# A change to a kernel

A Trainium2 kernel in Tile for eight cores. Each change is traced through the code before it is run; then its result is given, and at the end why.

## The inputs

From the reference program:

~~~python
D_MODEL = 1024
BATCH = 1
SEQ = 256
DEPTH = 2
N_MIXERS = 2
WINDOWS = (128, 512, 2048)
DILATIONS = (1, 4, 16)
N_GROUPS = len(WINDOWS)
N_HEADS = 16
HEAD_DIM = D_MODEL // N_HEADS
ROPE_THETA = 10000.0
POOL_SIZES = (2, 4, 8, 16)
N_POOL_GROUPS = len(POOL_SIZES)
POOL_CH = D_MODEL // N_POOL_GROUPS
D_FF = ((8 * D_MODEL // 3 + 255) // 256) * 256
N_EXPERTS = 8
TOP_K = 2
D_FF_EXPERT = 7 * D_MODEL // 2
MOE_BLOCK = 256
RMS_EPS = 1e-6
MASK_VALUE = -1e30
kernel_name = 'hybrid_dilated_attn_pool_moe_trunk'
_drawn_inputs = setup_float32
def setup_float32(seed: int = 0) -> dict:
    key = jax.random.key(0)
    ks = jax.random.split(key, 16)
    n_even = (DEPTH + 1) // 2
    n_odd = DEPTH // 2
    f32 = jnp.float32
    def nrm(k, shape, fan_in):
        return jax.random.normal(k, shape, f32) * (fan_in ** -0.5)
    def gain(k, shape):
        return 1.0 + 0.1 * jax.random.normal(k, shape, f32)
    return {
        'x': jax.random.normal(ks[0], (BATCH, SEQ, D_MODEL), f32),
        'mix_norm': gain(ks[1], (DEPTH, D_MODEL)),
        'ffn_norm': gain(ks[2], (DEPTH, D_MODEL)),
        'attn_w_qkv': nrm(ks[3], (n_even, D_MODEL, N_GROUPS * 3 * D_MODEL), D_MODEL),
        'attn_w_o': nrm(ks[4], (n_even, D_MODEL, D_MODEL), D_MODEL),
        'pool_w': nrm(ks[5], (n_odd, N_POOL_GROUPS, POOL_CH, POOL_CH), POOL_CH),
        'pool_scale': gain(ks[6], (n_odd, D_MODEL)),
        'dense_w_gate': nrm(ks[7], (n_even, D_MODEL, D_FF), D_MODEL),
        'dense_w_up': nrm(ks[8], (n_even, D_MODEL, D_FF), D_MODEL),
        'dense_w_down': nrm(ks[9], (n_even, D_FF, D_MODEL), D_FF),
        'moe_router': nrm(ks[10], (n_odd, D_MODEL, N_EXPERTS), D_MODEL),
        'moe_w_gate': nrm(ks[11], (n_odd, N_EXPERTS, D_MODEL, D_FF_EXPERT), D_MODEL),
        'moe_w_up': nrm(ks[12], (n_odd, N_EXPERTS, D_MODEL, D_FF_EXPERT), D_MODEL),
        'moe_w_down': nrm(ks[13], (n_odd, N_EXPERTS, D_FF_EXPERT, D_MODEL), D_FF_EXPERT),
        'final_norm': gain(ks[14], (D_MODEL,)),
    }
def setup_float32(seed=0):
    import zlib
    import numpy as np
    out = dict(_drawn_inputs(seed))
    spreads = {}
    factors = {}
    for name, (base, spread) in spreads.items():
        noise = np.random.default_rng([zlib.crc32(name.encode()), seed]).standard_normal(out[name].shape)
        drawn = base * np.exp(spread * noise) if base else spread * noise
        out[name] = __import__('jax').numpy.asarray(drawn.astype(out[name].dtype))
    for name, factor in factors.items():
        out[name] = (out[name] * factor).astype(out[name].dtype)
    return out
def setup_inputs():
    return {k: jnp.asarray(v).astype(jnp.bfloat16) for k, v in setup_float32(0).items()}
~~~

## The kernel

This version passes the check below.

~~~python
import numpy as np
import ml_dtypes
import concourse.bass as bass
from concourse import mybir
from concourse.libnrt import CoreAddress, get_dma_mask_from_physical, logical_to_physical_core_id
BF = mybir.dt.bfloat16
F32 = mybir.dt.float32
ACTF = mybir.ActivationFunctionType
OP = mybir.AluOpType
CORES = ("core_a", "core_b", "hbm")
GROUP = [list(range(8))]
P = 128
SEQ = 256
EPS = 1e-6
CAP = 80
XTRA = 256 - CAP
XH = XTRA // 2
TL = 48
BIG = 1024.0
NEG = -1e30
POOLS = (2, 4, 8, 16)
def input_shard_spec():
    return {
        "attn_w_o": (None, CORES, None),
        "dense_w_gate": (None, None, CORES),
        "dense_w_up": (None, None, CORES),
        "dense_w_down": (None, CORES, None),
        "moe_w_gate": (None, CORES, None, None),
        "moe_w_up": (None, CORES, None, None),
        "moe_w_down": (None, CORES, None, None),
    }
def _tables():
    pool = np.zeros((8, TL, 4, 32), np.float32)
    for r in range(8):
        src = 32 * r - 16 + np.arange(TL)[:, None]
        dst = 32 * r + np.arange(32)[None, :]
        for g, w in enumerate(POOLS):
            cnt = np.minimum(dst + 1, w).astype(np.float32)
            a = ((src >= 0) & (src <= dst) & (dst - src < w)) / cnt
            pool[r, :, g] = a - (src == dst)
    pool = pool.reshape(8, TL, 128).astype(ml_dtypes.bfloat16)
    inv = 10000.0 ** (-np.arange(0, 64, 2, dtype=np.float32) / 64)
    ang = np.arange(SEQ, dtype=np.float32)[None, :] * inv[:, None]
    trig = np.concatenate([np.cos(ang), np.sin(ang)], axis=1).astype(np.float32)
    hi = trig.astype(ml_dtypes.bfloat16)
    lo = (trig - hi.astype(np.float32)).astype(ml_dtypes.bfloat16)
    return pool, np.concatenate([hi, lo], axis=0)
def kernel(tc, ins, outs):
    nc = tc.nc
    out = outs[0]
    tpool, ttrig = _tables()
    cpool = nc.inline_tensor(tpool, name="tabpool")
    ctrig = nc.inline_tensor(ttrig, name="tabtrig")
    def raw(a):
        return a.ins if hasattr(a, "ins") and not isinstance(a.ins, (list, tuple)) else a
    def dep(a, b):
        tc.add_manual_dep(
            raw(a), raw(b).name,
            mybir.DependencyInfo(mybir.DependencyClass.Sync, mybir.DependencyReason.DATA),
            reason="order",
        )
    with (
        tc.sbuf_pool(name="sb", bufs=1) as sb,
        tc.sbuf_pool(name="t4", bufs=3) as t4,
        tc.sbuf_pool(name="t6", bufs=2) as t6,
        tc.sbuf_pool(name="wstream", bufs=26) as wsp,
        tc.sbuf_pool(name="work", bufs=2) as wk,
        tc.psum_pool(name="ps1", bufs=6) as ps1,
        tc.psum_pool(name="psr", bufs=1) as psr,
    ):
        def one(shape, dt=F32):
            return ps1.tile(shape, dt, name="one")
        def warm(n, src):
            jt = one([P, 512])
            for _ in range(n):
                nc.tensor.matmul(jt[:], src[:, 0:P], src, start=True, stop=True)
        def w3(n):
            return wk.tile([P, 768], F32, name="w3", bufs=3)[:, 0:n]
        def b3(n):
            return wk.tile([P, 768], BF, name="b3", bufs=8)[:, 0:n]
        def half(nm):
            return sb.tile([P, SEQ], BF, name=nm)
        stream = []
        def load(dst, src, depth=5):
            d = nc.sync.dma_start(out=dst, in_=src)
            if depth and len(stream) >= depth:
                dep(d, stream[-depth])
            stream.append(d)
            return d
        nc.scalar.preload_act_table_set("natural_log_exp_and_others")
        wz = sb.tile([P, 512], BF, name="wz")
        nc.vector.memset(wz[:], 0.0)
        warm(6, wz[:])
        x_tok = t4.tile([P, 2, 1024], BF, name="t4")
        xsrc = ins["x"][0].rearrange("(b p) d -> p b d", p=P)
        nc.scalar.dma_start(out=x_tok[:, 0, :], in_=xsrc[:, 0, :])
        nc.scalar.dma_start(out=x_tok[:, 1, :], in_=xsrc[:, 1, :])
        vec = sb.tile([40, P], BF, name="vec")
        nc.sync.dma_start(out=vec[0:16, :], in_=ins["mix_norm"][:, :].rearrange("l (k p) -> (l k) p", p=P))
        trig = sb.tile([64, 512], BF, name="trig")
        nc.sync.dma_start(out=trig[:], in_=ctrig[:, :])
        pid = nc.sync.partition_id()
        wqkv = sb.tile([P, 9, 8, P], BF, name="big")
        wsrc = ins["attn_w_qkv"][0].rearrange("(k p) (u c) -> p k u c", p=P, u=9)
        k32 = sb.tile([P, 512], F32, name="k32")
        xl = sb.tile([TL, 1024], BF, name="xl")
        poolA = sb.tile([TL, 128], BF, name="poolA")
        rt8 = sb.tile([8, 1024], BF, name="rt8")
        psrow = sb.tile([1, 1024], BF, name="psrow")
        order = [0, 1, 3, 4, 6, 7, 2, 5, 8]
        for slot, u in enumerate(order):
            load(wqkv[:, slot], wsrc[:, :, u, bass.ds(pid * P, P)], depth=0)
            if slot == 4:
                load(vec[16:32, :], ins["ffn_norm"][:, :].rearrange("l (k p) -> (l k) p", p=P), depth=0)
                load(vec[32:40, :], ins["final_norm"][:].rearrange("(k p) -> k p", p=P), depth=0)
            if slot == 5:
                load(xl[0:16, :], ins["x"][0][bass.ds((pid * 32 + 240) % 256, 16), :], depth=0)
                load(xl[16:48, :], ins["x"][0][bass.ds(pid * 32, 32), :], depth=0)
            if slot == 6:
                load(poolA[:], cpool[bass.ds(pid, 1)].rearrange("o p c -> (o p) c"), depth=0)
                load(rt8[:], ins["moe_router"][0].rearrange("(k p) e -> k (p e)", p=P), depth=0)
            if slot == 7:
                load(psrow[:], ins["pool_scale"][0].unsqueeze(0), depth=0)
        def wchunk():
            return wsp.tile([P, 2048], BF, name="wch")
        wo = wchunk()[:, 0:1024]
        load(wo, ins["attn_w_o"][0])
        wgu = []
        for nm in ("dense_w_gate", "dense_w_up"):
            parts = []
            for kk in range(2):
                a = wchunk()[:, 0:1408].rearrange("p (k c) -> p k c", k=4)
                load(a, ins[nm][0].rearrange("(k p) c -> p k c", p=P)[:, 4 * kk:4 * kk + 4, :])
                parts.append(a)
            wgu.append(parts)
        wd01 = wchunk()[:].rearrange("p (k c) -> p k c", k=2)
        wd2 = wchunk()
        dsr = ins["dense_w_down"][0]
        load(wd01[:, 0], dsr[0:128])
        load(wd01[:, 1], dsr[128:256])
        load(wd2[0:96, 0:1024], dsr[256:352])
        wd = [wd01[:, 0, :], wd01[:, 1, :], wd2[:, 0:1024]]
        pw = wchunk()[:].rearrange("p (k c) -> p k c", k=8)
        psrc = ins["pool_w"][0].rearrange("g (k p) c -> p (g k) c", p=P)
        for q in range(2):
            load(pw[:, 4 * q:4 * q + 4], psrc[:, 4 * q:4 * q + 4])
        gsrc = ins["moe_w_gate"][0, 0].rearrange("(k p) f -> p k f", p=P)
        usrc = ins["moe_w_up"][0, 0].rearrange("(k p) f -> p k f", p=P)
        dsrc = ins["moe_w_down"][0, 0].rearrange("(j p) d -> p j d", p=P)
        NCH = 14
        gch, uch, dch = [], [], []
        for c in range(NCH):
            for lst, s in ((gch, gsrc), (uch, usrc)):
                a = wchunk()[:].rearrange("p (k c) -> p k c", k=8)
                for q0, q1 in ((0, 3), (3, 6), (6, 8)):
                    load(a[:, q0:q1], s[:, q0:q1, c * 256:(c + 1) * 256])
                lst.append(a)
        down_plan = [(c, 4, 0, 512) for c in range(0, 28, 4)]
        for n0 in (512, 768):
            down_plan += [(0, 8, n0, 256), (8, 8, n0, 256), (16, 8, n0, 256), (24, 4, n0, 256)]
        down_map = {}
        def load_down(i):
            c0, nj, n0, w = down_plan[i]
            v = wchunk()[:, 0:nj * w].rearrange("p (j d) -> p j d", j=nj)
            step = 1024 // w
            for q in range(0, nj, step):
                load(v[:, q:q + step], dsrc[:, c0 + q:c0 + q + step, n0:n0 + w])
            for j in range(nj):
                down_map[n0, c0 + j] = v[:, j, :]
        ones16 = sb.tile([P, P], BF, name="ones16")
        nc.gpsimd.memset(ones16[:], 1.0)
        ident_t = sb.tile([P, P], BF, name="ident")
        ident = ident_t[:]
        nc.gpsimd.affine_select(out=ident, in_=ones16[:], pattern=[[-1, P]], compare_op=OP.is_equal, fill=0.0, base=0, channel_multiplier=1)
        epst = sb.tile([P, 1], F32, name="epst")
        nc.gpsimd.memset(epst[:], EPS)
        rep64 = sb.tile([64, 4, 32], BF, name="rep64")
        for i in range(2):
            nc.gpsimd.tensor_copy(rep64[32 * i:32 * i + 32], ident_t[32 * i:32 * i + 32, 32 * i:32 * i + 32].unsqueeze(1).to_broadcast([32, 4, 32]))
        rot_t = sb.tile([P, 2, 2, 32], BF, name="rot")
        idv = ident.rearrange("p (h a c) -> p h a c", h=2, a=2)
        nc.gpsimd.tensor_scalar(out=rot_t[:, :, 0, :], in0=idv[:, :, 1, :], scalar1=-1.0, scalar2=None, op0=OP.mult)
        nc.gpsimd.tensor_copy(rot_t[:, :, 1, :], idv[:, :, 0, :])
        rot = rot_t[:].rearrange("p h a c -> p (h a c)")
        onesf = sb.tile([P, P], F32, name="onesf")
        nc.gpsimd.memset(onesf[:], 1.0)
        fp = t6.tile([P, 2, 8, 4, TL], BF, name="fp", bufs=1)
        nc.gpsimd.memset(fp[:, :, 0, :, 0:16], 0.0)
        iot = sb.tile([P, SEQ], F32, name="iot")
        nc.gpsimd.iota(iot[:], pattern=[[1, SEQ]], base=-int(BIG), channel_multiplier=0, allow_small_or_imprecise_dtypes=True)
        mask = sb.tile([P, 3, 2, P], BF, name="mask")
        nc.gpsimd.memset(mask[:], 0.0)
        nc.gpsimd.affine_select(out=mask[:, 0, 0, :], in_=mask[:, 0, 0, :], pattern=[[1, P]], compare_op=OP.is_ge, fill=NEG, base=0, channel_multiplier=-1)
        nc.gpsimd.affine_select(out=mask[:, :, 1, :], in_=mask[:, :, 1, :], pattern=[[0, 3], [-1, P]], compare_op=OP.is_ge, fill=NEG, base=0, channel_multiplier=1)
        tri_t = sb.tile([P, P], BF, name="tri")
        tri = tri_t[:]
        nc.gpsimd.affine_select(out=tri, in_=ones16[:], pattern=[[1, P]], compare_op=OP.is_gt, fill=0.0, base=0, channel_multiplier=-1)
        gv = sb.tile([P, 40], F32, name="gv")
        def gains(a, b):
            pv = one([P, b - a], BF)
            nc.tensor.transpose(pv[:], vec[a:b, :], ident[a:b, a:b])
            nc.vector.tensor_copy(gv[:, a:b], pv[:])
        gains(0, 16)
        def gb(i, n):
            return gv[:, 8 * i:8 * i + 8].unsqueeze(2).to_broadcast([P, 8, n])
        def rstd_from(ss, rows, cols, name):
            v = sb.tile([P, 2], F32, name=name + "v")
            nc.scalar.activation(v[0:rows, 0:cols], ss, ACTF.Ln, scale=1.0 / 1024, bias=epst[0:rows, :])
            r = sb.tile([P, 2], F32, name=name)
            rstd_from.last = nc.scalar.activation(r[0:rows, 0:cols], v[0:rows, 0:cols], ACTF.Exp, scale=-0.5)
            return r
        ss0 = sb.tile([P, 2], F32, name="ss0")
        ssp = sb.tile([P, 2], F32, name="ssp")
        xg = t4.tile([P, 8, SEQ], BF, name="t4")
        pxs = [one([P, 2, SEQ], BF) for _ in range(4)]
        for b in range(2):
            for k in range(8):
                nc.tensor.transpose(pxs[k // 2][:, k % 2, b * P:(b + 1) * P], x_tok[:, b, k * P:(k + 1) * P], ident)
        sqj = w3(512)
        nc.vector.scalar_tensor_tensor(out=sqj, in0=x_tok[:, 0, 0:512], scalar=1.0, in1=x_tok[:, 0, 0:512], op0=OP.mult, op1=OP.mult, accum_out=ssp[:, 0:1])
        nc.vector.scalar_tensor_tensor(out=sqj, in0=x_tok[:, 0, 512:1024], scalar=1.0, in1=x_tok[:, 0, 512:1024], op0=OP.mult, op1=OP.mult, accum_out=ssp[:, 1:2])
        nc.gpsimd.tensor_tensor(out=ss0[:, 0:1], in0=ssp[:, 0:1], in1=ssp[:, 1:2], op=OP.add)
        jk1 = sb.tile([P, 28 * CAP], BF, name="mh")[:, 0:1024]
        nc.scalar.activation(jk1, x_tok[:, 1, :], ACTF.Square, accum_out=ss0[:, 1:2])
        for q in range(4):
            if q < 3:
                nc.vector.tensor_tensor(out=xg[:, 2 * q:2 * q + 2, :], in0=pxs[q][:], in1=gv[:, 2 * q:2 * q + 2].unsqueeze(2).to_broadcast([P, 2, SEQ]), op=OP.mult)
            else:
                for kk in range(2):
                    k = q * 2 + kk
                    nc.scalar.activation(xg[:, k, :], pxs[q][:, kk, :], ACTF.Copy, scale=gv[:, k:k + 1])
        rstd0 = rstd_from(ss0[:], P, 2, "rstd0")
        dgf = w3(256).rearrange("p (b t) -> p b t", b=2)
        nc.vector.tensor_tensor(out=dgf, in0=ident.unsqueeze(1).to_broadcast([P, 2, P]), in1=rstd0[:].unsqueeze(2).to_broadcast([P, 2, P]), op=OP.mult)
        ptrig = one([P, 512])
        nc.tensor.matmul(ptrig[:], rep64[:].rearrange("p a c -> p (a c)"), trig[:], start=True, stop=True)
        strig = w3(512)
        nc.scalar.copy(strig, ptrig[:])
        rb0 = one([P, SEQ])
        def project(i):
            pq = one([P, SEQ])
            for k in range(8):
                nc.tensor.matmul(pq[:], wqkv[:, i, k, :], xg[:, k, :], start=(k == 0), stop=(k == 7))
            return pq
        def rotate(i, pq):
            ab = b3(512).rearrange("p (s t) -> p s t", s=2)
            nc.vector.tensor_tensor(out=ab, in0=pq[:].unsqueeze(1).to_broadcast([P, 2, SEQ]), in1=k32[:].rearrange("p (s t) -> p s t", s=2), op=OP.mult)
            return ab
        def rotate_sum(i, ab):
            pr = one([P, SEQ])
            nc.tensor.matmul(pr[:], ident, ab[:, 0, :], start=True, stop=False)
            nc.tensor.matmul(pr[:], rot, ab[:, 1, :], start=False, stop=True)
            t = half(f"qk{i}")
            nc.scalar.copy(t[:], pr[:])
            return t
        qk = []
        pq = project(0)
        nc.tensor.matmul(rb0[:], onesf[:], dgf.rearrange("p b t -> p (b t)"), start=True, stop=True)
        nc.vector.tensor_tensor(out=k32[:].rearrange("p (s t) -> p s t", s=2), in0=strig.rearrange("p (s t) -> p s t", s=2), in1=rb0[:].unsqueeze(1).to_broadcast([P, 2, SEQ]), op=OP.mult)
        for i in range(6):
            ab = rotate(i, pq)
            if i < 5:
                pq = project(i + 1)
            qk.append(rotate_sum(i, ab))
        for g, n in ((1, 4), (2, 16)):
            bres = sb.tile([n, P], BF, name=f"bres{g}")
            nc.gpsimd.tensor_copy(bres[:].rearrange("r (a c) -> r a c", c=n), ident_t[0:n, 0:n].unsqueeze(1).to_broadcast([n, P // n, n]))
            pm = one([P, P])
            nc.tensor.matmul(pm[:], bres[:], bres[:], start=True, stop=True)
            rm = sb.tile([P, P], BF, name=f"rm{g}")
            nc.vector.tensor_scalar(out=rm[:], in0=pm[:], scalar1=-1.0, scalar2=-NEG, op0=OP.add, op1=OP.mult)
            nc.gpsimd.tensor_tensor(out=mask[:, g], in0=mask[:, g], in1=rm[:].unsqueeze(1).to_broadcast([P, 2, P]), op=OP.add)
        nc.vector.scalar_tensor_tensor(out=tri, in0=ident, scalar=-BIG, in1=tri, op0=OP.mult, op1=OP.add)
        vt = sb.tile([P, 2, 3, P], BF, name="e1")
        def project_v(g):
            pvv = one([P, 2, P])
            for b in range(2):
                for k in range(8):
                    nc.tensor.matmul(pvv[:, b, :], xg[:, k, b * P:(b + 1) * P], wqkv[:, 6 + g, k, :], start=(k == 0), stop=(k == 7))
            nc.vector.tensor_tensor(out=vt[:, :, g, :], in0=pvv[:], in1=rstd0[:].unsqueeze(2).to_broadcast([P, 2, P]), op=OP.mult)
        lsum = sb.tile([P, 4], F32, name="lsum")
        probs = {}
        def scores(b, h):
            w = P * (b + 1)
            S = w3(3 * w).rearrange("p (g k) -> p g k", g=3)
            mx = None
            for gs in (((0, 1, 2),) if b == 0 else ((0, 1), (2,))):
                pS = one([P, len(gs), w])
                for i, g in enumerate(gs):
                    nc.tensor.matmul(pS[:, i, :], qk[2 * g][64 * h:64 * h + 64, b * P:(b + 1) * P], qk[2 * g + 1][64 * h:64 * h + 64, 0:w], start=True, stop=True)
                m2 = wk.tile([P, 1], F32, name="mx", bufs=4)
                mk = mask[:, gs[0]:gs[-1] + 1, 1, :] if b == 0 else mask[:, gs[0]:gs[-1] + 1].rearrange("p g b k -> p g (b k)")
                nc.vector.tensor_tensor_reduce(
                    out=S[:, gs[0]:gs[-1] + 1, :], in0=pS[:], in1=mk, scale=-0.125,
                    scalar=(3e38 if mx is None else mx[:]), op0=OP.add, op1=OP.min, accum_out=m2[:])
                mx = m2
            pr_ = b3(3 * w)
            nc.scalar.activation(pr_, S.rearrange("p g k -> p (g k)"), ACTF.Exp, scale=-1.0, bias=mx[:], accum_out=lsum[:, 2 * b + h:2 * b + h + 1])
            probs[b, h] = pr_
        PTs = {}
        def flip(b, h):
            nb = 3 * (b + 1)
            pT = one([P, nb, P], BF)
            for i in range(nb):
                nc.tensor.transpose(pT[:, i, :], probs[b, h][:, i * P:(i + 1) * P], ident)
            PT = b3(nb * P).rearrange("p (i q) -> p i q", i=nb)
            (nc.vector.tensor_copy if b == 1 else nc.scalar.copy)(PT, pT[:])
            PTs[b, h] = PT
        o_tok = sb.tile([P, 2, P], BF, name="o_tok")
        rl = sb.tile([P, 4], F32, name="rl")
        pos_ = {}
        def attend(b):
            po = one([P, 2, 64])
            nb = 3 * (b + 1)
            for h in range(2):
                for i in range(nb):
                    g, kb = i // (b + 1), i % (b + 1)
                    nc.tensor.matmul(po[:, h, :], PTs[b, h][:, i, :], vt[:, kb, g, h * 64:(h + 1) * 64], start=(i == 0), stop=(i == nb - 1))
            nc.vector.tensor_tensor(out=o_tok[:, b, :].rearrange("p (h c) -> p h c", h=2), in0=po[:], in1=rl[:, 2 * b:2 * b + 2].unsqueeze(2).to_broadcast([P, 2, 64]), op=OP.mult)
        scores(1, 0)
        scores(1, 1)
        project_v(0)
        flip(1, 0)
        scores(0, 0)
        scores(0, 1)
        project_v(1)
        flip(1, 1)
        flip(0, 0)
        flip(0, 1)
        nc.vector.reciprocal(rl[:], lsum[:])
        project_v(2)
        poT = one([P, SEQ], BF)
        oT = half("qk0")
        for b in (1, 0):
            attend(b)
        for b in (1, 0):
            nc.tensor.transpose(poT[:, b * P:(b + 1) * P], o_tok[:, b, :], ident)
        nc.vector.tensor_copy(oT[:], poT[:])
        fpv = fp[:].rearrange("p q s k t -> p q s (k t)")
        def partial_out(lhs, rhs, nk, dst_ident):
            rc = t6.tile([P, 2, 8, 4 * TL], BF, name="rc", bufs=1)
            with tc.collective(replica_groups=GROUP, shared_outs=[rc[:]], sems=2) as cc:
                incs = []
                for q in range(2):
                    for d in range(2):
                        pd = one([P, 2, SEQ])
                        for dd in range(2):
                            for j in range(nk):
                                nc.tensor.matmul(pd[:, dd, :], lhs(j, 4 * q + 2 * d + dd), rhs(j), start=(j == 0), stop=(j == nk - 1))
                        pv4 = pd[:].rearrange("p k (s t) -> p k s t", s=8)
                        o_main = fp[:, q, :, 2 * d:2 * d + 2, 16:48].rearrange("p s k t -> p k s t")
                        o_halo = fp[:, q, 1:8, 2 * d:2 * d + 2, 0:16].rearrange("p s k t -> p k s t")
                        cp = nc.scalar.copy if d == 0 else nc.vector.tensor_copy
                        cp(o_main, pv4)
                        cp(o_halo, pv4[:, :, 0:7, 16:32])
                    incs.append(cc.remote_dma_broadcast_einops(rc[:, q], fpv[:, q], remote_sem=cc.sems[q], rearrange="R p S f -> S p R f"))
                for q in range(2):
                    cc.wait_inc(cc.sems[q], incs[q], acquire=[rc[:, q]])
            warm(5, fp[:, 1].rearrange("p s k t -> p (s k t)")[:, 0:512])
            for q in range(2):
                for r in range(8):
                    nc.tensor.matmul(resq[q][:].rearrange("p k t -> p (k t)"), dst_ident, rc[:, q, r, :], start=False, stop=(r == 7), skip_group_check=True)
        gains(0, 40)
        resq = [psr.tile([P, 4, TL], F32, name=f"res{q}") for q in range(2)]
        for k in range(8):
            nc.tensor.matmul(resq[k // 4][:, k % 4, :], xl[:, k * P:(k + 1) * P], ident[0:TL, 0:TL], start=(k % 4 == 0), stop=(k % 4 == 3))
        partial_out(lambda j, d: wo[:, d * P:(d + 1) * P], lambda j: oT[:], 1, ident)
        def gh(i, q, n):
            return gv[:, 8 * i + 4 * q:8 * i + 4 * q + 4].unsqueeze(2).to_broadcast([P, 4, n])
        sq1 = wk.tile([P, 8, TL], BF, name="sq", bufs=2)
        xg1 = w3(256).rearrange("p (k t) -> p k t", k=8)
        for q in range(2):
            nc.scalar.activation(sq1[:, 4 * q:4 * q + 4, 0:32], resq[q][:, :, 16:48], ACTF.Square)
            nc.vector.tensor_tensor(out=xg1[:, 4 * q:4 * q + 4, :], in0=resq[q][:, :, 16:48], in1=gh(2, q, 32), op=OP.mult)
        pst = one([P, 32])
        for k in range(8):
            nc.tensor.matmul(pst[:], ones16[:], sq1[:, k, 0:32], start=(k == 0), stop=(k == 7))
        lnv = sb.tile([P, 32], F32, name="lnv")
        nc.scalar.activation(lnv[:], pst[:], ACTF.Ln, scale=1.0 / 1024, bias=epst[:])
        rb1 = sb.tile([P, 32], F32, name="rb1")
        ex1 = nc.scalar.activation(rb1[:], lnv[:], ACTF.Exp, scale=-0.5)
        h1 = half("qk1")
        h1w = fp[:, 1].rearrange("p s k t -> p (s k t)")[:, 0:512]
        nc.vector.tensor_tensor(out=h1[:].rearrange("p (k t) -> p k t", k=8), in0=xg1, in1=rb1[:].unsqueeze(1).to_broadcast([P, 8, 32]), op=OP.mult)
        h1a = t4.tile([P, 8, 8, 32], BF, name="t4")
        h1v = h1a[:].rearrange("p r k t -> p r (k t)")
        with tc.collective(replica_groups=GROUP, shared_outs=[h1v], sems=1) as cc:
            (r_,) = cc.sems
            inc = cc.remote_dma_broadcast_einops(h1v, h1[:], remote_sem=r_, repeat="R p f -> S p R f")
            cc.wait_inc(r_, inc, acquire=[h1v])
        tl = nc.scalar.preload_act_table_set("exp_and_others")
        dep(tl, ex1)
        psb = sb.tile([TL, 1024], F32, name="big")
        for q in range(2):
            pb = one([TL, 512])
            nc.tensor.matmul(pb[:], ones16[0:1, 0:TL], psrow[:, q * 512:(q + 1) * 512], start=True, stop=True)
            nc.vector.tensor_copy(psb[:, q * 512:(q + 1) * 512], pb[:])
        prt = one([P, 8, 8], BF)
        for e in range(8):
            nc.tensor.transpose(prt[:, e, :], rt8[:].rearrange("k (p e) -> k e p", e=8)[:, e, :], ident[0:8, 0:8])
        gR = sb.tile([P, 8, 8], F32, name="gR")
        nc.vector.tensor_tensor(out=gR[:], in0=prt[:].rearrange("p e k -> p k e"), in1=gb(3, 8), op=OP.mult)
        rhl = sb.tile([P, 8, 16], BF, name="rhl")
        nc.vector.tensor_copy(rhl[:, :, 0:8], gR[:])
        nc.vector.tensor_tensor(out=rhl[:, :, 8:16], in0=gR[:], in1=rhl[:, :, 0:8], op=OP.subtract)
        warm(5, h1w)
        identh = sb.tile([P, P], BF, name="identh")
        nc.vector.tensor_scalar(out=identh[:], in0=ident, scalar1=0.5, scalar2=None, op0=OP.mult)
        hid = sb.tile([P, 3, SEQ], BF, name="e1")
        for j in range(3):
            m = 128 if j < 2 else 96
            pf = [one([P, SEQ]), one([P, SEQ])]
            for s, w in enumerate(wgu):
                for k in range(8):
                    nc.tensor.matmul(pf[s][0:m, :].rearrange("p (r t) -> p r t", r=8), w[k // 4][:, k % 4, j * P:j * P + m], h1a[:, :, k, :], start=(k == 0), stop=(k == 7))
            th = w3(256)
            lt = nc.scalar.activation(th[0:m], pf[0][0:m, :], ACTF.Tanh, scale=0.5)
            hh = w3(256)
            nc.vector.scalar_tensor_tensor(out=hh[0:m], in0=th[0:m], scalar=1.0, in1=pf[0][0:m, :], op0=OP.add, op1=OP.mult)
            nc.vector.tensor_tensor(out=hid[0:m, j, :], in0=hh[0:m], in1=pf[1][0:m, :], op=OP.mult)
        partial_out(lambda j, d: wd[j][0:(128 if j < 2 else 96), d * P:(d + 1) * P], lambda j: hid[0:(128 if j < 2 else 96), j, :], 3, identh[:])
        dep(nc.scalar.preload_act_table_set("natural_log_exp_and_others"), lt)
        sq2 = wk.tile([P, 8, TL], BF, name="sq", bufs=2)
        xg2 = b3(384).rearrange("p (k t) -> p k t", k=8)
        for q in range(2):
            nc.scalar.activation(sq2[:, 4 * q:4 * q + 4, :], resq[q][:], ACTF.Square)
            nc.vector.tensor_tensor(out=xg2[:, 4 * q:4 * q + 4, :], in0=resq[q][:], in1=gh(1, q, TL), op=OP.mult)
        pst = one([TL, 1])
        for k in range(8):
            nc.tensor.matmul(pst[:], sq2[:, k, :], ones16[:, 0:1], start=(k == 0), stop=(k == 7))
        rstd2 = rstd_from(pst[:], TL, 1, "rstd2")
        u = wk.tile([TL, 1024], BF, name="u", bufs=1)
        for q in range(2):
            pu = one([TL, 512])
            for g in range(2):
                for kk in range(2):
                    k = 4 * q + 2 * g + kk
                    nc.tensor.matmul(pu[:, g * 256:(g + 1) * 256], xg2[:, k, :], pw[:, k, :], start=(kk == 0), stop=(kk == 1))
            nc.vector.scalar_tensor_tensor(out=u[:, q * 512:(q + 1) * 512], in0=pu[:], scalar=rstd2[0:TL, 0:1], in1=psb[:, q * 512:(q + 1) * 512], op0=OP.mult, op1=OP.mult)
        for k in range(8):
            g = k // 2
            nc.tensor.matmul(resq[k // 4][:, k % 4, 16:48], u[:, k * P:(k + 1) * P], poolA[:, g * 32:(g + 1) * 32], start=False, stop=(k % 4 == 3), skip_group_check=True)
        def half_scale(ptr, rs, out_tile):
            nc.scalar.activation(out_tile[:, 0:512], ptr[0][:], ACTF.Copy, scale=rs[0:32, 0:1])
            nc.vector.tensor_scalar(out=out_tile[:, 512:1024], in0=ptr[1][:], scalar1=rs[0:32, 0:1], scalar2=None, op0=OP.mult)
        def oq(q):
            return resq[q][:, :, 16:48]
        sq3 = wk.tile([P, 8, TL], BF, name="sq", bufs=2)
        xg3 = b3(256).rearrange("p (k t) -> p k t", k=8)
        xh = b3(256).rearrange("p (k t) -> p k t", k=8)
        xlo = b3(256).rearrange("p (k t) -> p k t", k=8)
        hv = [slice(0, 4), slice(4, 8)]
        nc.scalar.activation(sq3[:, hv[0], 0:32], oq(0), ACTF.Square)
        nc.scalar.copy(xh[:, hv[0], :], oq(0))
        nc.vector.tensor_tensor(out=xg3[:, hv[1], :], in0=oq(1), in1=gh(3, 1, 32), op=OP.mult)
        nc.scalar.activation(sq3[:, hv[1], 0:32], oq(1), ACTF.Square)
        nc.scalar.copy(xh[:, hv[1], :], oq(1))
        nc.vector.tensor_tensor(out=xg3[:, hv[0], :], in0=oq(0), in1=gh(3, 0, 32), op=OP.mult)
        nc.vector.tensor_tensor(out=xlo[:, hv[0], :], in0=oq(0), in1=xh[:, hv[0], :], op=OP.subtract)
        nc.vector.tensor_tensor(out=xlo[:, hv[1], :], in0=oq(1), in1=xh[:, hv[1], :], op=OP.subtract)
        ptr = [one([32, 512], BF), one([32, 512], BF)]
        for k in (4, 5, 6, 7, 0, 1, 2, 3):
            nc.tensor.transpose(ptr[k // 4][:, k % 4 * P:(k % 4 + 1) * P], xg3[:, k, :], ident)
        ps3 = one([32, 1])
        for k in range(8):
            nc.tensor.matmul(ps3[:], sq3[:, k, 0:32], ones16[:, 0:1], start=(k == 0), stop=(k == 7))
        rstd3 = rstd_from(ps3[:], 32, 1, "rstd3")
        h4 = sb.tile([32, 1024], BF, name="k32")
        half_scale(ptr, rstd3, h4)
        plg = one([32, 16])
        n = 0
        for src in (xh, xlo):
            for k in range(8):
                nc.tensor.matmul(plg[:], src[:, k, :], rhl[:, k, :], start=(n == 0), stop=(n == 15))
                n += 1
        l1 = sb.tile([32, 8], F32, name="l1")
        nc.vector.tensor_copy(l1[:], plg[:, 8:16])
        lg = sb.tile([32, 8], F32, name="lg")
        nc.vector.tensor_tensor(out=lg[:], in0=plg[:, 0:8], in1=l1[:], op=OP.add)
        top = sb.tile([32, 8], F32, name="top")
        nc.vector.max(out=top[:], in_=lg[:])
        msk = sb.tile([32, 8], BF, name="msk")
        nc.vector.tensor_scalar(out=msk[:], in0=lg[:], scalar1=top[:, 1:2], scalar2=None, op0=OP.is_ge)
        dl = sb.tile([32, 8], F32, name="dl")
        nc.vector.tensor_scalar(out=dl[:], in0=lg[:], scalar1=top[:, 0:1], scalar2=None, op0=OP.subtract)
        el = sb.tile([32, 8], F32, name="el")
        ge = nc.scalar.activation(el[:], dl[:], ACTF.Exp, scale=rstd3[0:32, 0:1])
        dep(nc.scalar.preload_act_table_set("exp_and_others"), ge)
        em = sb.tile([32, 8], F32, name="em")
        es = sb.tile([32, 1], F32, name="es")
        nc.vector.scalar_tensor_tensor(out=em[:], in0=el[:], scalar=1.0, in1=msk[:], op0=OP.mult, op1=OP.mult, accum_out=es[:])
        nc.vector.reciprocal(es[:], es[:])
        gt = sb.tile([32, 8], F32, name="gt")
        nc.vector.tensor_scalar(out=gt[:], in0=em[:], scalar1=es[:], scalar2=0.5, op0=OP.mult, op1=OP.mult)
        h4a = t4.tile([P, 2, 1024], BF, name="t4")
        mka = sb.tile([P, 2, 1], BF, name="mka")
        gta = sb.tile([P, 2, 1], F32, name="gta")
        sz = {"b": 2, "p": 16}
        with tc.collective(replica_groups=GROUP, shared_outs=[h4a[:], mka[:], gta[:]], sems=3) as cc:
            ra, rb_, rc_ = cc.sems
            i0 = cc.remote_dma_broadcast_einops(h4a[:], h4[:], remote_sem=ra, repeat="R (b p) f -> S (R p) b f", sizes=sz)
            i1 = cc.remote_dma_broadcast_einops(mka[:], msk[:].unsqueeze(2), remote_sem=rb_, rearrange="R (b p) S w -> S (R p) b w", sizes=sz)
            i2 = cc.remote_dma_broadcast_einops(gta[:], gt[:].unsqueeze(2), remote_sem=rc_, rearrange="R (b p) S w -> S (R p) b w", sizes=sz)
            cc.wait_inc(rb_, i1, acquire=[mka[:]])
            cc.wait_inc(ra, i0, acquire=[h4a[:]])
            cc.wait_inc(rc_, i2, acquire=[gta[:]])
        big = sb.tile([P, 38 * XTRA + 512], BF, name="big")
        yx = sb.tile([XH, 2, 1024], BF, name="mh")
        ext = sb.tile([P, 8, SEQ], BF, name="ext")
        nc.gpsimd.memset(ext[:], 0.0)
        wt = wk.tile([P, 2 * XTRA], F32, name="u", bufs=1)
        wx = [t4.tile([P, 2048], BF, name="t4") for _ in range(2)]
        ppos = one([P, 2])
        nc.tensor.matmul(ppos[:, 0:2], tri, mka[:, :, 0], start=True, stop=False)
        nc.tensor.matmul(ppos[:, 1:2], ones16[:], mka[:, 0, :], start=False, stop=True)
        pcnt = one([1, 1])
        for b in range(2):
            nc.tensor.matmul(pcnt[:], ones16[:, 0:1], mka[:, b, :], start=(b == 0), stop=(b == 1))
        pos = sb.tile([P, 2], F32, name="pos")
        nc.vector.tensor_copy(pos[:], ppos[:])
        cnt = sb.tile([1, 1], mybir.dt.int32, name="cnt")
        nc.vector.tensor_copy(cnt[:], pcnt[:])
        sel = sb.tile([P, 2, CAP], BF, name="sel")
        for b in range(2):
            nc.vector.tensor_scalar(out=sel[:, b, :], in0=iot[:, 0:CAP], scalar1=pos[:, b:b + 1], scalar2=None, op0=OP.is_equal)
        hs = sb.tile([P, 8, CAP], BF, name="e1")
        for q in range(2):
            pg = one([P, 4, CAP])
            for kk in range(4):
                k = 4 * q + kk
                for b in range(2):
                    nc.tensor.matmul(pg[:, kk, :], h4a[:, b, k * P:(k + 1) * P], sel[:, b, :], start=(b == 0), stop=(b == 1))
            if q == 0:
                nc.vector.tensor_copy(hs[:, 0:4, :], pg[:])
            else:
                nc.scalar.copy(hs[:, 4:8, :], pg[:])
        nsel = nc.values_load(
            cnt[0:1, 0:1], engines=[mybir.EngineType.PE, mybir.EngineType.Activation, mybir.EngineType.DVE],
            min_val=0, max_val=SEQ, skip_runtime_bounds_check_because="a sum of 256 flags that are 0 or 1")
        fsem = {e: tc.alloc_semaphore("over_" + e) for e in "pvad"}
        with tc.If(nsel > CAP):
            bank = [one([P, 512]) for _ in range(6)]
            with tc.tile_critical(sync_engine=mybir.EngineType.Activation):
                selx = big[:, 0:2 * XTRA].rearrange("p (b c) -> p b c", b=2)
                hsx = big[:, 2 * XTRA:10 * XTRA].rearrange("p (k c) -> p k c", k=8)
                mhx = big[:, 10 * XTRA:38 * XTRA]
                combx = big[0:XH, 38 * XTRA:38 * XTRA + 512].rearrange("p (h t) -> p h t", h=2)
                seen = dict.fromkeys("pvad", 0)
                def mark(e, inst, n=1):
                    inst.then_inc(fsem[e], n)
                    seen[e] += n
                def after(eng, e):
                    eng.wait_ge(fsem[e], seen[e])
                for b in range(2):
                    mark("v", nc.vector.tensor_scalar(out=selx[:, b, :], in0=iot[:, CAP:SEQ], scalar1=pos[:, b:b + 1], scalar2=None, op0=OP.is_equal))
                after(nc.tensor, "v")
                for q in range(4):
                    pg = bank[q][:, 0:2 * XTRA].rearrange("p (k c) -> p k c", k=2)
                    for kk in range(2):
                        for b in range(2):
                            m = nc.tensor.matmul(pg[:, kk, :], h4a[:, b, (2 * q + kk) * P:(2 * q + kk + 1) * P], selx[:, b, :], start=(b == 0), stop=(b == 1))
                mark("p", m)
                after(nc.vector, "p")
                for q in range(4):
                    mark("v", nc.vector.tensor_copy(hsx[:, 2 * q:2 * q + 2, :], bank[q][:, 0:2 * XTRA].rearrange("p (k c) -> p k c", k=2)))
                for b in range(2):
                    mark("v", nc.vector.tensor_scalar(out=selx[:, b, :], in0=selx[:, b, :], scalar1=gta[:, b, :], scalar2=None, op0=OP.mult))
                after(nc.tensor, "v")
                pcb = bank[4].bitcast(BF)[0:XH, 0:512].rearrange("p (h t) -> p h t", h=2)
                for h in range(2):
                    for b in range(2):
                        m = nc.tensor.transpose(pcb[:, h, b * P:(b + 1) * P], selx[:, b, h * XH:(h + 1) * XH], ident)
                mark("p", m)
                after(nc.vector, "p")
                for h in range(2):
                    mark("v", nc.vector.tensor_copy(combx[:, h, :].rearrange("p (r b t) -> p b r t", b=2, t=16), pcb[:, h].rearrange("p (b r t) -> p b r t", b=2, t=16)))
                loop_engines = [mybir.EngineType.PE, mybir.EngineType.Activation, mybir.EngineType.DVE]
                b0 = dict(seen)
                with nc.Fori(0, NCH, 1, engines=loop_engines) as i:
                    wvs = [t[:].rearrange("p (s k c) -> p s k c", s=2, k=8) for t in wx]
                    for u in range(2):
                        nc.scalar.wait_ge(fsem["p"], i * 2 + (b0["p"] + u - 1))
                        for s, src in enumerate((gsrc, usrc)):
                            nc.scalar.dma_start(out=wvs[u][:, s], in_=src[:, :, bass.ds(i * 256 + u * P, P)]).then_inc(fsem["d"], 16)
                    for u in range(2):
                        nc.tensor.wait_ge(fsem["d"], i * 64 + (b0["d"] + 32 * u + 32))
                        nc.tensor.wait_ge(fsem["v"], i * 4 + (b0["v"] + 2 * u))
                        for s in range(2):
                            for k in range(8):
                                m = nc.tensor.matmul(bank[s][:, 0:XTRA], wvs[u][:, s, k, :], hsx[:, k, :], start=(k == 0), stop=(k == 7))
                        m.then_inc(fsem["p"], 1)
                        nc.scalar.wait_ge(fsem["p"], i * 2 + (b0["p"] + u + 1))
                        nc.scalar.activation(wt[:, 0:XTRA], bank[0][:, 0:XTRA], ACTF.Tanh, scale=0.5).then_inc(fsem["a"], 1)
                        nc.vector.wait_ge(fsem["a"], i * 2 + (b0["a"] + u + 1))
                        nc.vector.scalar_tensor_tensor(out=wt[:, XTRA:2 * XTRA], in0=wt[:, 0:XTRA], scalar=1.0, in1=bank[0][:, 0:XTRA], op0=OP.add, op1=OP.mult).then_inc(fsem["v"], 1)
                        nc.vector.wait_ge(fsem["v"], i * 4 + (b0["v"] + 2 * u + 1))
                        nc.vector.tensor_tensor(out=mhx[:, bass.ds(i * (2 * XTRA) + u * XTRA, XTRA)], in0=wt[:, XTRA:2 * XTRA], in1=bank[1][:, 0:XTRA], op=OP.mult).then_inc(fsem["v"], 1)
                for e, n in (("p", 2), ("d", 64), ("a", 2), ("v", 4)):
                    seen[e] += n * NCH
                after(nc.tensor, "v")
                zr = ext[:].rearrange("p k t -> p (k t)")
                for n in range(4):
                    nc.tensor.matmul(bank[n][0:XH, :], zr[:, 0:XH], zr[:, 0:512], start=True, stop=False, skip_group_check=True)
                b1 = dict(seen)
                with nc.Fori(0, 7, 1, engines=loop_engines[:2]) as i:
                    for u in range(2):
                        wv = wx[u][:].rearrange("p (j d) -> p j d", j=2)
                        nc.scalar.wait_ge(fsem["p"], i * 2 + (b1["p"] + u - 1))
                        nc.scalar.dma_start(out=wv, in_=dsrc[:, bass.ds(i * 4 + 2 * u, 2), :]).then_inc(fsem["d"], 16)
                        nc.tensor.wait_ge(fsem["d"], i * 32 + (b1["d"] + 16 * u + 16))
                        for j in range(2):
                            for h in range(2):
                                for q in range(2):
                                    m = nc.tensor.matmul(bank[2 * h + q][0:XH, :], mhx[:, bass.ds(i * (4 * XTRA) + ((2 * u + j) * XTRA + h * XH), XH)], wv[:, j, q * 512:(q + 1) * 512], start=False, stop=False, skip_group_check=True)
                        m.then_inc(fsem["p"], 1)
                for e, n in (("p", 14), ("d", 224)):
                    seen[e] += n
                for n in range(4):
                    m = nc.tensor.matmul(bank[n][0:XH, :], zr[:, 0:XH], zr[:, 0:512], start=False, stop=True, skip_group_check=True)
                mark("p", m)
                after(nc.vector, "p")
                for i in range(4):
                    mark("v", nc.vector.tensor_copy(yx[:, i // 2, i % 2 * 512:(i % 2 + 1) * 512], bank[i][0:XH, :]))
                after(nc.tensor, "v")
                for k in range(8):
                    for h in range(2):
                        m = nc.tensor.matmul(bank[k // 2][:, k % 2 * SEQ:(k % 2 + 1) * SEQ], yx[:, h, k * P:(k + 1) * P], combx[:, h, :], start=(h == 0), stop=(h == 1))
                mark("p", m)
                after(nc.vector, "p")
                for k in range(8):
                    mark("v", nc.vector.tensor_copy(ext[:, k, :], bank[k // 2][:, k % 2 * SEQ:(k % 2 + 1) * SEQ]))
        selg = sb.tile([P, 2, CAP], BF, name="selg")
        for b in range(2):
            nc.vector.tensor_scalar(out=selg[:, b, :], in0=sel[:, b, :], scalar1=gta[:, b, :], scalar2=None, op0=OP.mult)
        mh = sb.tile([P, 28, CAP], BF, name="mh")
        comb = sb.tile([CAP, SEQ], BF, name="comb")
        for c in range(NCH):
            pe = one([P, 2, 2, CAP])
            for f in range(2):
                for s, w in enumerate((gch[c], uch[c])):
                    for k in range(8):
                        nc.tensor.matmul(pe[:, s, f, :], w[:, k, f * P:(f + 1) * P], hs[:, k, :], start=(k == 0), stop=(k == 7))
            load_down(c)
            if c == NCH - 1:
                load_down(NCH)
            th = w3(2 * CAP).rearrange("p (f c) -> p f c", f=2)
            lt = nc.scalar.activation(th, pe[:, 0], ACTF.Tanh, scale=0.5)
            hh = w3(2 * CAP).rearrange("p (f c) -> p f c", f=2)
            nc.vector.scalar_tensor_tensor(out=hh, in0=th, scalar=1.0, in1=pe[:, 0], op0=OP.add, op1=OP.mult)
            nc.vector.tensor_tensor(out=mh[:, 2 * c:2 * c + 2, :], in0=hh, in1=pe[:, 1], op=OP.mult)
            if c == 2:
                pcb = one([P, SEQ], BF)
                for b in range(2):
                    nc.tensor.transpose(pcb[0:CAP, b * P:(b + 1) * P], selg[:, b, :], ident)
                nc.scalar.copy(comb[:].rearrange("p (r b t) -> p b r t", b=2, t=16), pcb[0:CAP, :].rearrange("p (b r t) -> p b r t", b=2, t=16))
        dep(nc.scalar.preload_act_table_set("natural_log_exp_and_others"), lt)
        y = sb.tile([CAP, 1024], BF, name="y")
        part = t4.tile([P, 2048], BF, name="t4")
        mrecv = t4.tile([P, 2048], BF, name="t4")
        sq4 = wk.tile([P, 8, TL], BF, name="sq", bufs=2)
        xg4 = b3(256).rearrange("p (k t) -> p k t", k=8)
        ptr = [one([32, 512], BF), one([32, 512], BF)]
        ps4 = one([32, 1])
        pieces = [(0, 4, 0), (4, 2, 512), (6, 2, 768)]
        def piece_view(t, pi):
            k0, nk, _ = pieces[pi]
            return t[:, k0 * 256:(k0 + nk) * 256].rearrange("p (s f) -> p s f", s=8)
        def down(pi):
            k0, nk, n0 = pieces[pi]
            w = nk * P
            py = one([P, 512])
            for j in range(28):
                nc.tensor.matmul(py[0:CAP, 0:w], mh[:, j, :], down_map[n0, j], start=(j == 0), stop=(j == 27))
            nc.vector.tensor_copy(y[:, n0:n0 + w], py[0:CAP, 0:w])
        def combine(pi):
            k0, nk, n0 = pieces[pi]
            pview = part[:, k0 * 256:(k0 + nk) * 256].rearrange("p (s k t) -> p s k t", s=8, k=nk)
            for d in range(nk):
                pd = one([P, SEQ])
                nc.tensor.matmul(pd[:], ident, ext[:, k0 + d, :], start=True, stop=False)
                nc.tensor.matmul(pd[:], y[:, (k0 + d) * P:(k0 + d + 1) * P], comb[:], start=False, stop=True)
                cp = nc.scalar.copy if d % 2 == 0 else nc.vector.tensor_copy
                cp(pview[:, :, d, :], pd[:].rearrange("p (s t) -> p s t", s=8))
        def finish_sum(pi):
            k0, nk, _ = pieces[pi]
            mv = mrecv[:, k0 * 256:(k0 + nk) * 256].rearrange("p (r k t) -> p r k t", r=8, k=nk)
            tgt = resq[k0 // 4][:, k0 % 4:k0 % 4 + nk, 16:48]
            for r in range(8):
                nc.tensor.matmul(tgt, ident, mv[:, r], start=False, stop=(r == 7), skip_group_check=True)
            nc.scalar.activation(sq4[:, k0:k0 + nk, 0:32], tgt, ACTF.Square)
            nc.vector.tensor_tensor(out=xg4[:, k0:k0 + nk, :], in0=tgt, in1=gv[:, 32 + k0:32 + k0 + nk].unsqueeze(2).to_broadcast([P, nk, 32]), op=OP.mult)
        def finish_flip(pi):
            k0, nk, _ = pieces[pi]
            for k in range(k0, k0 + nk):
                nc.tensor.matmul(ps4[:], sq4[:, k, 0:32], ones16[:, 0:1], start=(k == 0), stop=(k == 7))
            for k in range(k0, k0 + nk):
                nc.tensor.transpose(ptr[k // 4][:, k % 4 * P:(k % 4 + 1) * P], xg4[:, k, :], ident)
        with tc.collective(replica_groups=GROUP, shared_outs=[mrecv[:]], sems=3) as cc:
            def send(pi):
                return cc.remote_dma_broadcast_einops(piece_view(mrecv, pi), piece_view(part, pi), remote_sem=cc.sems[pi], rearrange="R p S f -> S p R f")
            def arrive(pi, inc):
                k0, nk, _ = pieces[pi]
                cc.wait_inc(cc.sems[pi], inc, acquire=[mrecv[:, k0 * 256:(k0 + nk) * 256]])
            down(0)
            combine(0)
            i0 = send(0)
            down(1)
            combine(1)
            i1 = send(1)
            arrive(0, i0)
            finish_sum(0)
            finish_flip(0)
            down(2)
            combine(2)
            i2 = send(2)
            arrive(1, i1)
            finish_sum(1)
            finish_flip(1)
            arrive(2, i2)
        finish_sum(2)
        finish_flip(2)
        rstd4 = rstd_from(ps4[:], 32, 1, "rstd4")
        yo = sb.tile([32, 1024], BF, name="yo")
        half_scale(ptr, rstd4, yo)
        xf = t4.tile([P, 2, 1024], BF, name="t4")
        nc.gpsimd.memset(xf[:], 0.0)
        with tc.collective(replica_groups=GROUP, shared_outs=[xf[:]], sems=1) as cc:
            for arm in tc.SwitchCoreId([mybir.EngineType.Pool], n=128):
                rank = arm.logical % 8
                root = CoreAddress.from_physical(logical_to_physical_core_id(arm.logical - rank, arm.node_id_4))
                legal = get_dma_mask_from_physical(int(arm) % 128, logical_to_physical_core_id(arm.logical - rank, arm.node_id_4))
                mask8, n8 = 0, 0
                for bit in range(16):
                    if legal >> bit & 1 and n8 < 8:
                        mask8 |= 1 << bit
                        n8 += 1
                assert n8 == 8
                cc.remote_dma(xf[32 * (rank % 4):32 * (rank % 4) + 32, rank // 4, :], yo[:], remote_sem=cc.sems[0], pid=root.pnc, routing_id=root.rid, dma_engine_mask=mask8)
                if rank == 0:
                    cc.wait_inc(cc.sems[0], 64, acquire=[xf[:]])
        for b in range(2):
            (nc.sync if b == 0 else nc.scalar).dma_start(out=out[0][b * P:(b + 1) * P, :], in_=xf[:, b, :])
~~~

## The check

Each version is built for the chip and then run in the instruction-level simulator with its race detector on. The run must end, and the outputs must be finite and agree with the reference within bounds. A version can fail by a data race, a semaphore race, a deadlock, NaN or inf, wrong values, a read of memory that it has not written, or a refusal by the build. The simulator fills memory that was never written with NaN and refuses most reads of bytes that still belong to an earlier tile. Tile gives a tile its slot at its first write; tiles of one tag take their slots in the order in which the code first writes them, while other ready work may be reordered; a deadlock over slots is found when the kernel is built.

## Change 1, to the kernel above

~~~diff
--- before.py
+++ after.py
@@ -12,7 +12,7 @@
 P = 128
 SEQ = 256
 EPS = 1e-6
-CAP = 80
+CAP = 60
 XTRA = 256 - CAP
 XH = XTRA // 2
 TL = 48
@@ -537,7 +537,7 @@
         nsel = nc.values_load(
             cnt[0:1, 0:1], engines=[mybir.EngineType.PE, mybir.EngineType.Activation, mybir.EngineType.DVE],
             min_val=0, max_val=SEQ, skip_runtime_bounds_check_because="a sum of 256 flags that are 0 or 1")
-        fsem = {e: tc.alloc_semaphore("over_" + e) for e in "pvad"}
+        fsem = {e: tc.alloc_semaphore("over_" + e) for e in "pvade"}
         with tc.If(nsel > CAP):
             bank = [one([P, 512]) for _ in range(6)]
             with tc.tile_critical(sync_engine=mybir.EngineType.Activation):
@@ -545,7 +545,7 @@
                 hsx = big[:, 2 * XTRA:10 * XTRA].rearrange("p (k c) -> p k c", k=8)
                 mhx = big[:, 10 * XTRA:38 * XTRA]
                 combx = big[0:XH, 38 * XTRA:38 * XTRA + 512].rearrange("p (h t) -> p h t", h=2)
-                seen = dict.fromkeys("pvad", 0)
+                seen = dict.fromkeys("pvade", 0)
                 def mark(e, inst, n=1):
                     inst.then_inc(fsem[e], n)
                     seen[e] += n
@@ -581,9 +581,9 @@
                     for u in range(2):
                         nc.scalar.wait_ge(fsem["p"], i * 2 + (b0["p"] + u - 1))
                         for s, src in enumerate((gsrc, usrc)):
-                            nc.scalar.dma_start(out=wvs[u][:, s], in_=src[:, :, bass.ds(i * 256 + u * P, P)]).then_inc(fsem["d"], 16)
+                            nc.scalar.dma_start(out=wvs[u][:, s], in_=src[:, :, bass.ds(i * 256 + u * P, P)]).then_inc(fsem["de"[u]], 16)
                     for u in range(2):
-                        nc.tensor.wait_ge(fsem["d"], i * 64 + (b0["d"] + 32 * u + 32))
+                        nc.tensor.wait_ge(fsem["de"[u]], i * 32 + (b0["de"[u]] + 32))
                         nc.tensor.wait_ge(fsem["v"], i * 4 + (b0["v"] + 2 * u))
                         for s in range(2):
                             for k in range(8):
@@ -595,7 +595,7 @@
                         nc.vector.scalar_tensor_tensor(out=wt[:, XTRA:2 * XTRA], in0=wt[:, 0:XTRA], scalar=1.0, in1=bank[0][:, 0:XTRA], op0=OP.add, op1=OP.mult).then_inc(fsem["v"], 1)
                         nc.vector.wait_ge(fsem["v"], i * 4 + (b0["v"] + 2 * u + 1))
                         nc.vector.tensor_tensor(out=mhx[:, bass.ds(i * (2 * XTRA) + u * XTRA, XTRA)], in0=wt[:, XTRA:2 * XTRA], in1=bank[1][:, 0:XTRA], op=OP.mult).then_inc(fsem["v"], 1)
-                for e, n in (("p", 2), ("d", 64), ("a", 2), ("v", 4)):
+                for e, n in (("p", 2), ("d", 32), ("e", 32), ("a", 2), ("v", 4)):
                     seen[e] += n * NCH
                 after(nc.tensor, "v")
                 zr = ext[:].rearrange("p k t -> p (k t)")
@@ -606,14 +606,14 @@
                     for u in range(2):
                         wv = wx[u][:].rearrange("p (j d) -> p j d", j=2)
                         nc.scalar.wait_ge(fsem["p"], i * 2 + (b1["p"] + u - 1))
-                        nc.scalar.dma_start(out=wv, in_=dsrc[:, bass.ds(i * 4 + 2 * u, 2), :]).then_inc(fsem["d"], 16)
-                        nc.tensor.wait_ge(fsem["d"], i * 32 + (b1["d"] + 16 * u + 16))
+                        nc.scalar.dma_start(out=wv, in_=dsrc[:, bass.ds(i * 4 + 2 * u, 2), :]).then_inc(fsem["de"[u]], 16)
+                        nc.tensor.wait_ge(fsem["de"[u]], i * 16 + (b1["de"[u]] + 16))
                         for j in range(2):
                             for h in range(2):
                                 for q in range(2):
                                     m = nc.tensor.matmul(bank[2 * h + q][0:XH, :], mhx[:, bass.ds(i * (4 * XTRA) + ((2 * u + j) * XTRA + h * XH), XH)], wv[:, j, q * 512:(q + 1) * 512], start=False, stop=False, skip_group_check=True)
                         m.then_inc(fsem["p"], 1)
-                for e, n in (("p", 14), ("d", 224)):
+                for e, n in (("p", 14), ("d", 112), ("e", 112)):
                     seen[e] += n
                 for n in range(4):
                     m = nc.tensor.matmul(bank[n][0:XH, :], zr[:, 0:XH], zr[:, 0:512], start=False, stop=True, skip_group_check=True)
~~~

### Trace

1. The diff, hunk by hunk.
 - `CAP = 60`: XTRA becomes 196 and XH 98. It touches sel, hs, selg, mh, comb, y, yx, wt, big, pg and pe, and the branch `tc.If(nsel > CAP)`.
 - `fsem` over "pvade" adds a semaphore `over_e`; `seen` gains "e".
 - Gate/up loop: DMAs into wx[u] increment `fsem["de"[u]]`, and PE waits on it with stride 32.
 - Bookkeeping: d 32 and e 32 per trip.
 - Down loop: the same split with stride 16; bookkeeping d 112, e 112.

2. Is the branch reached? Top-2 of 8 over 256 tokens gives 512 flags over eight cores, a mean of 64. At least one core holds 64 or more (barring ties, which only add flags), so the branch runs. Every line in it matters.

3. Shapes with XTRA = 196.
 - `pg = bank[q][:, 0:2 * XTRA]` is 392 of 512 fp32.
 - big is 38*196+512 = 7960 elements, 15920 bytes, below the 18432 bytes of wqkv in that tag.
 - wt is 392 fp32, 1568 bytes, under the 2048 of u.
 - In tag "mh", jk1 slices 1024 of 28*60 = 1680; yx takes 4096 bytes and now sets the tag's size, below the former 4480.
 - mhx: the last write ends at 13*392+196+196 = 5488 = 28*196. The last read is 6*784+3*196+98, plus 98, also 5488.
 - combx has 512 columns and 98 partitions. No index leaves its buffer.

4. Matmul operands. K = 98 for yx against combx and K = 60 for y against comb, both from partition 0. M = 98 for `bank[n][0:XH, :]` now spans four quadrants instead of three. The zero matmul with `start=True` uses the same 98 rows before the accumulating ones, and by the Trainium skill's PSUM page the clear covers the bank over every quadrant written, so the later `start=False` matmuls add onto bits set for those rows. Transposes write pcb in runs of 128 bf16, whole words. pe is [P,2,2,60], 240 fp32, with its groups opened and closed in turn in one bank. All legal.

5. Counts before the first loop.
 - v: two selx writes (2), four hsx copies (6), two gate multiplies (8), two combx copies (10).
 - p: gather 1, transposes 2.
 - So b0 is p=2, v=10, d=e=a=0.
 - Does the in-place selx multiply race with the gather? DVE waits p>=1 after PE waited v>=2, so both the earlier write and PE's read precede it.
 - Bank 4 is read before v=10, and the loop's first matmul waits v>=10.

6. Gate/up loop, trip 0. ACT waits p>=1 and issues two DMAs on d; it waits p>=2 and issues two on e. PE waits d>=32, which needs both 16s; e cannot contribute. Then u=1 waits e>=32. Trip 7: u=0 waits p>=15 (the value after trip 6's u=0 matmul), and PE waits d>=256. Trip 13: d>=448, e>=448. Can a later DMA's partial increments satisfy an earlier wait? DMA d of trip i+1 is issued only after p>=2i+3, which PE reaches after its wait d>=32i+32. At most one pair is in flight per semaphore and the wait takes its full sum, so the Trainium skill's DMA warning about two transfers sharing a count is met: no partial sum is waited on. The former shared d allowed u=1 completions to fill u=0's count; the split removes that.

7. Is wx overwritten while read? wx[0] of trip i waits p>=2i+1, the completion of trip i-1's u=0 matmul (2+2(i-1)+1). wx[1] waits 2i+2, the u=1 matmul. Both match.

8. PSUM in the loop. PE waits v>=4i+10+2u, so DVE's reads of banks 0 and 1 are finished, and ACT's Tanh read precedes them through a. DVE reads bank 0 only after `fsem["a"]`, so ACT and DVE do not share it at once. wt's second half is read after v>=4i+11+2u. Tanh overwrites wt's first half after p, itself behind v.

9. After the loop: `seen` gives p=30, v=66, a=28, d=448, e=448. Issued increments: 14 trips of two 16s per semaphore, 448 each. Equal. PE waits v>=66 before the zero matmuls and so before reading mhx.

10. Down loop. Trip 0: u=0 waits p>=29, the value after trip 13's u=0 matmul, the last reader of wx[0]; u=1 waits p>=30. PE waits d>=464, then e>=464. Trip 3: d>=512. Trip 6: d>=560, e>=560; 7*16 = 112 matches the bookkeeping. The next DMA into wx[0] waits p>=2i+31, after PE's wait. One DMA is in flight per semaphore.

11. Could ACT and PE block each other? In the gate loop ACT's waits for trip i need only matmuls of trip i-1, and PE's needs DMAs already issued. In the down loop the same holds. No cycle.

12. Tail. p is 44, then 45 after the closing zero matmuls; DVE waits 45 and writes yx; PE waits v=70 before writing banks 0-3 again; p=46; DVE then overwrites ext, whose zero reads ended by p=45. The accumulating pairs for even and odd k in one bank are sequential.

13. Values. Ranks 0-59 go through sel, 60-255 through selx with `iot[:, CAP:SEQ]`, 196 columns; an unselected token's pos is non-negative and iot lies in [-1024,-769], so no match. gt carries the 0.5 on both routes. ext and y·comb are added in combine. Down order: mhx slot 2i+u matches dsrc's j. The rounding of ext to bf16 is small.

14. Slots. t4 has three: h4a, wx0 and wx1 fill them once x_tok, xg and h1a are done; part and mrecv follow. A core without overflow may run ahead and send into mrecv while a peer still uses wx; the waiting for peers is inside `tc.collective`, whose lines are not printed. How the critical section joins its engines at entry and end is likewise not printed.

15. Weighing. No fault was followed to a failure. The riskiest access is PE's read of wx[u] while the other buffer's DMA is in flight; `nc.tensor.wait_ge(fsem["de"[u]], i * 32 + (b0["de"[u]] + 32))` closes it. The remaining doubt is the now certain branch. The forecast is a pass.

Verdict before the run: it passes the check (chance of passing: 80 in 100).

### Result

The version passed the check.

## Why change 1 passed

A near version failed with a semaphore race:

~~~text
concourse.bass_interp.WorkerRaceCondition: Worker process crashed during simulation: 2 (exit code 1), 6 (exit code 1), 7 (exit code 1), 8 (exit code 1)
Worker 2 raised bass_rust.SemaphoreRace: PE (I-5030) waits for semaphore $112 over_d >= 32, which can be met by Activation (I-1119) (incremented it to 16), Activation (I-1120) (incremented it to 32) and also by Activation (I-1120) (incremented it to 32), Activation (I-1124) (incremented it to 48): on hardware the wait may pass after either.
(The other workers' errors are in this exception's `raised`, and on stderr.)
~~~

From that version to this one:

~~~diff
--- before.py
+++ after.py
@@ -538,5 +538,5 @@
             cnt[0:1, 0:1], engines=[mybir.EngineType.PE, mybir.EngineType.Activation, mybir.EngineType.DVE],
             min_val=0, max_val=SEQ, skip_runtime_bounds_check_because="a sum of 256 flags that are 0 or 1")
-        fsem = {e: tc.alloc_semaphore("over_" + e) for e in "pvad"}
+        fsem = {e: tc.alloc_semaphore("over_" + e) for e in "pvade"}
         with tc.If(nsel > CAP):
             bank = [one([P, 512]) for _ in range(6)]
@@ -546,5 +546,5 @@
                 mhx = big[:, 10 * XTRA:38 * XTRA]
                 combx = big[0:XH, 38 * XTRA:38 * XTRA + 512].rearrange("p (h t) -> p h t", h=2)
-                seen = dict.fromkeys("pvad", 0)
+                seen = dict.fromkeys("pvade", 0)
                 def mark(e, inst, n=1):
                     inst.then_inc(fsem[e], n)
@@ -582,7 +582,7 @@
                         nc.scalar.wait_ge(fsem["p"], i * 2 + (b0["p"] + u - 1))
                         for s, src in enumerate((gsrc, usrc)):
-                            nc.scalar.dma_start(out=wvs[u][:, s], in_=src[:, :, bass.ds(i * 256 + u * P, P)]).then_inc(fsem["d"], 16)
+                            nc.scalar.dma_start(out=wvs[u][:, s], in_=src[:, :, bass.ds(i * 256 + u * P, P)]).then_inc(fsem["de"[u]], 16)
                     for u in range(2):
-                        nc.tensor.wait_ge(fsem["d"], i * 64 + (b0["d"] + 32 * u + 32))
+                        nc.tensor.wait_ge(fsem["de"[u]], i * 32 + (b0["de"[u]] + 32))
                         nc.tensor.wait_ge(fsem["v"], i * 4 + (b0["v"] + 2 * u))
                         for s in range(2):
@@ -596,5 +596,5 @@
                         nc.vector.wait_ge(fsem["v"], i * 4 + (b0["v"] + 2 * u + 1))
                         nc.vector.tensor_tensor(out=mhx[:, bass.ds(i * (2 * XTRA) + u * XTRA, XTRA)], in0=wt[:, XTRA:2 * XTRA], in1=bank[1][:, 0:XTRA], op=OP.mult).then_inc(fsem["v"], 1)
-                for e, n in (("p", 2), ("d", 64), ("a", 2), ("v", 4)):
+                for e, n in (("p", 2), ("d", 32), ("e", 32), ("a", 2), ("v", 4)):
                     seen[e] += n * NCH
                 after(nc.tensor, "v")
@@ -607,6 +607,6 @@
                         wv = wx[u][:].rearrange("p (j d) -> p j d", j=2)
                         nc.scalar.wait_ge(fsem["p"], i * 2 + (b1["p"] + u - 1))
-                        nc.scalar.dma_start(out=wv, in_=dsrc[:, bass.ds(i * 4 + 2 * u, 2), :]).then_inc(fsem["d"], 16)
-                        nc.tensor.wait_ge(fsem["d"], i * 32 + (b1["d"] + 16 * u + 16))
+                        nc.scalar.dma_start(out=wv, in_=dsrc[:, bass.ds(i * 4 + 2 * u, 2), :]).then_inc(fsem["de"[u]], 16)
+                        nc.tensor.wait_ge(fsem["de"[u]], i * 16 + (b1["de"[u]] + 16))
                         for j in range(2):
                             for h in range(2):
@@ -614,5 +614,5 @@
                                     m = nc.tensor.matmul(bank[2 * h + q][0:XH, :], mhx[:, bass.ds(i * (4 * XTRA) + ((2 * u + j) * XTRA + h * XH), XH)], wv[:, j, q * 512:(q + 1) * 512], start=False, stop=False, skip_group_check=True)
                         m.then_inc(fsem["p"], 1)
-                for e, n in (("p", 14), ("d", 224)):
+                for e, n in (("p", 14), ("d", 112), ("e", 112)):
                     seen[e] += n
                 for n in range(4):
~~~

The overflow branch now runs: 512 routing flags over eight cores average 64, so some core exceeds `CAP = 60`. Its riskiest access is PE's read of `wx[u]` while the other buffer's DMAs are in flight. ACT issues both halves early, within a trip behind only `nc.scalar.wait_ge(fsem["p"], i * 2 + (b0["p"] + u - 1))`.

The near version put all four DMAs of a trip on `fsem["d"]`. Its message says that over_d >= 32 can be met by I-1119 and I-1120, or by I-1120 and I-1124. I-1124 raises the count to 48, so it is the third DMA on that semaphore, the first of u=1, and PE could read a half-landed `wx[0]`. The Trainium skill's DMA page states the rule: two transfers in flight on one semaphore let the later one fill the earlier one's count.

Here `.then_inc(fsem["de"[u]], 16)` and `i * 32 + (b0["de"[u]] + 32)` make the wait equal everything issued on that semaphore. The next pair needs p >= 2i+3 on `over_d` and p >= 2i+4 on `over_e`, which PE reaches only after the wait on that semaphore. The down loop repeats this with 16 per trip, and the totals agree: 448, then 560 on each semaphore.

The starting kernel had the shared count too. It likely passed because no core exceeded `CAP = 80`, so the branch never ran; the routing counts are not printed.

The trace in hindsight. The forecast was right. Step 6 decided it: one pair in flight per semaphore, with the wait taking its full sum. It also named the near version's fault, u=1 completions filling u=0's count. Step 10 carried the same argument through the down loop. Step 11 is false in one clause: in the gate loop ACT also waits, at `i * 2 + (b0["p"] + u + 1)`, for trip i's own matmuls before each Tanh, and PE's u=1 wait on `fsem["v"]` needs DVE's u=0 work of the same trip. There is still no cycle, because ACT issues both pairs of DMAs before its first Tanh wait. Step 14 rested on left-out lines: how the critical section joins its engines, and what `tc.collective` waits for before peers write `mrecv`. The pass settles those doubts in the simulator for this schedule; no chip run is shown. Step 2's average of 64 agrees with the near run, where a wait of the branch was reached.

To carry over. When a changed constant makes a hand-synchronised branch run for the first time, check each DMA wait in it: every increment that can be issued on that semaphore before the wait passes must be part of the count waited for or be ordered after the increments that are. Double-buffered loads on one shared semaphore fail this test unless the wait takes the full sum of all loads in flight on it or each load is issued only after the one before it has landed, and one semaphore per buffer passes it when a reload waits for the buffer's reader.
